# A change to a kernel

A Trainium2 kernel in Tile for eight cores. Each change is traced through the code before it is run; then its result is given, and at the end why.

## The inputs

From the reference program:

~~~python
D_MODEL = 1024
BATCH = 1
SEQ = 512
DEPTH = 1
GRID_W = 64
CTX_LEN = 256
RET_HEADS = 8
RET_QK_DIM = 64
RET_V_DIM = 128
RET_QK_WIDTH = RET_HEADS * RET_QK_DIM
RET_V_WIDTH = RET_HEADS * RET_V_DIM
CHUNK = 128
POOL_WINDOWS = (2, 4, 8, 16)
POOL_GROUPS = len(POOL_WINDOWS)
POOL_GROUP_DIM = 128
POOL_WIDTH = POOL_GROUPS * POOL_GROUP_DIM
D_FF = 2816
CONV_K = 3
N_MOD = 6
LN_EPS = 1e-6
DEEPNORM_ALPHA = (2.0 * DEPTH) ** 0.25
DEEPNORM_BETA = (8.0 * DEPTH) ** -0.25
IN_SIZES = (RET_QK_WIDTH, RET_V_WIDTH, RET_QK_WIDTH, RET_V_WIDTH, POOL_WIDTH, D_MODEL, D_MODEL)
IN_WIDTH = sum(IN_SIZES)
KV_COLS = RET_QK_WIDTH + RET_V_WIDTH
kernel_name = "hybrid_retention_pool_convffn_dit"
_drawn_inputs = setup_float32
def setup_float32(seed: int = 0) -> dict:
    key = jax.random.key(0)
    ks = jax.random.split(key, 24)
    D = D_MODEL
    nrm = lambda k, shape, s: jax.random.normal(k, shape, jnp.float32) * s
    base_logit = jnp.log(2.0 ** (5.0 + jnp.arange(RET_HEADS, dtype=jnp.float32)) - 1.0)
    return {
        "x": nrm(ks[0], (BATCH, SEQ, D), 1.0),
        "c": nrm(ks[1], (BATCH, D), 1.0),
        "ctx": nrm(ks[2], (BATCH, CTX_LEN, D), 1.0),
        "c_ctx": nrm(ks[3], (D,), 1.0),
        "w_ada": nrm(ks[4], (DEPTH, D, N_MOD * D), D ** -0.5),
        "b_ada": nrm(ks[5], (DEPTH, N_MOD * D), 0.02),
        "w_in": nrm(ks[6], (DEPTH, D, IN_WIDTH), D ** -0.5),
        "ret_decay_logit": base_logit[None, None, :] + nrm(ks[7], (DEPTH, 2, RET_HEADS), 0.05),
        "pool_w": nrm(ks[8], (DEPTH, POOL_GROUPS, POOL_GROUP_DIM, POOL_GROUP_DIM), POOL_GROUP_DIM ** -0.5),
        "pool_scale": 1.0 + nrm(ks[9], (DEPTH, POOL_WIDTH), 0.1),
        "w_branch_ret": nrm(ks[10], (DEPTH, RET_V_WIDTH, D), RET_V_WIDTH ** -0.5),
        "w_branch_pool": nrm(ks[11], (DEPTH, POOL_WIDTH, D), POOL_WIDTH ** -0.5),
        "w_out": nrm(ks[12], (DEPTH, D, D), D ** -0.5 * DEEPNORM_BETA),
        "ln1_g": 1.0 + nrm(ks[13], (DEPTH, D), 0.02),
        "ln1_b": nrm(ks[14], (DEPTH, D), 0.02),
        "w_up": nrm(ks[15], (DEPTH, D, 2 * D_FF), D ** -0.5),
        "conv_w": nrm(ks[16], (DEPTH, CONV_K, CONV_K, 2 * D_FF), 1.0 / CONV_K),
        "conv_b": nrm(ks[17], (DEPTH, 2 * D_FF), 0.02),
        "w_down": nrm(ks[18], (DEPTH, D_FF, D), D_FF ** -0.5 * DEEPNORM_BETA),
        "ln2_g": 1.0 + nrm(ks[19], (DEPTH, D), 0.02),
        "ln2_b": nrm(ks[20], (DEPTH, D), 0.02),
    }
def setup_float32(seed=0):
    import zlib
    import numpy as np
    out = dict(_drawn_inputs(seed))
    spreads = {}
    factors = {'b_ada': 2.921,
     'pool_scale': 3.287,
     'ln1_b': 2.749,
     'conv_b': 7.778,
     'ln2_g': 2.834,
     'ln2_b': 2.95}
    for name, (base, spread) in spreads.items():
        noise = np.random.default_rng([zlib.crc32(name.encode()), seed]).standard_normal(out[name].shape)
        drawn = base * np.exp(spread * noise) if base else spread * noise
        out[name] = __import__('jax').numpy.asarray(drawn.astype(out[name].dtype))
    for name, factor in factors.items():
        out[name] = (out[name] * factor).astype(out[name].dtype)
    return out
def setup_inputs():
    return {k: jnp.asarray(v).astype(jnp.bfloat16) for k, v in setup_float32(0).items()}
~~~

## The kernel

This version passes the check below.

~~~python
import math
import numpy as np
from concourse import mybir, bass
DT = mybir.dt.bfloat16
F32 = mybir.dt.float32
A = mybir.AluOpType
AF = mybir.ActivationFunctionType
X = mybir.AxisListType.X
ALPHA = 2.0 ** 0.25
EPS = 1e-6
ALL = ("core_a", "core_b", "hbm")
G = [list(range(8))]
def input_shard_spec():
    return {
        "x": (None, ALL, None),
        "ctx": (None, ALL, None),
        "c": (None, ALL),
        "c_ctx": (ALL,),
        "w_ada": (None, ALL, None),
        "ret_decay_logit": (None, None, ALL),
        "w_branch_ret": (None, None, ALL),
        "w_branch_pool": (None, None, ALL),
        "w_out": (None, ALL, None),
        "w_down": (None, ALL, None),
    }
def band_table():
    t = np.zeros((4, 128, 4, 144), np.float32)
    for g, w in enumerate((2, 4, 8, 16)):
        for i in range(512):
            lo, hi = max(i - w // 2, 0), min(i + w // 2, 512)
            for j in range(lo, hi):
                t[g, j % 128, j // 128, i - 128 * (j // 128) + 8] += 1.0 / (hi - lo)
            t[g, i % 128, i // 128, i % 128 + 8] -= 1.0
    return t
def kernel(tc, ins, outs):
    nc = tc.nc
    out = outs[0]
    bf = mybir.dt.np(DT)
    V, S, P, T, SY = nc.vector, nc.scalar, nc.gpsimd, nc.tensor, nc.sync
    ident_d = nc.inline_tensor(np.eye(128, dtype=np.float32).astype(bf), name="ident_c")
    band_d = nc.inline_tensor(band_table().astype(bf), name="band_c")
    with tc.sbuf_pool(name="sb", bufs=1) as sb, tc.psum_pool(name="ps", bufs=1) as pp, tc.manual_schedule(engines=None):
        cnt = [0]
        share = {"og": "uT", "zgt": "xg", "W0": "cg", "W1": "zg0", "W2": "zg1", "dgw": "sd", "w_": "d1",
                 "act0": "wqkv", "act2": "wg", "m1": "qp", "ta": "xn", "tb": "dd",
                 "mg2": "mg1", "Pb": "D"}
        for q in range(4):
            share[f"ds{q}"], share[f"dr{q}"] = f"ms{q}", f"mr{q}"
        def st(shape, dt=DT, name=None):
            cnt[0] += 1
            name = name or f"t{cnt[0]}"
            return sb.tile(shape, dt, name=name, tag="tag_" + share.get(name, name))
        def bank(i, shape, dt=F32, name=None):
            cnt[0] += 1
            return pp.tile(shape, dt, name=name or f"p{cnt[0]}", tag=f"b{i}")
        def after(inst, dep):
            tc.add_manual_dep(
                inst.ins, dep.ins.name,
                mybir.DependencyInfo(mybir.DependencyClass.Sync, mybir.DependencyReason.DATA),
                reason="load order")
            return inst
        def bc(v, n, axis):
            shp = list(v.shape)
            shp.insert(axis, n)
            return v.unsqueeze(axis).to_broadcast(shp)
        def TS(o, x, s1, op0, s2=None, op1=None):
            if op1 is None:
                return V.tensor_scalar(out=o, in0=x, scalar1=s1, scalar2=None, op0=op0)
            return V.tensor_scalar(out=o, in0=x, scalar1=s1, scalar2=s2, op0=op0, op1=op1)
        def TT(o, x, y, op):
            return V.tensor_tensor(out=o, in0=x, in1=y, op=op)
        def ST(o, x, sc, y, o0, o1):
            return V.scalar_tensor_tensor(out=o, in0=x, scalar=sc, in1=y, op0=o0, op1=o1)
        def act_(o, x, f, **k):
            return S.activation(out=o, in_=x, func=f, **k)
        def mm_(o, l, r, start=True, stop=True, **k):
            return T.matmul(o, lhsT=l, rhs=r, start=start, stop=stop, **k)
        w_in = ins["w_in"][0]
        def col(pid, lo, n):
            return w_in[:, bass.ds(pid * n + lo, n)].rearrange("(k p) c -> p k c", p=128)
        x0 = st([96, 1024], name="x0")
        wada = st([128, 6144], name="wada")
        ident = st([128, 128], name="ident")
        wqkv = st([128, 8, 256], name="wqkv")
        c2 = st([128, 2], name="c2")
        lgt = st([128, 2], name="lgt")
        prm = st([48, 128], name="prm")
        prn = st([20, 128], name="prn")
        wp = st([128, 8, 64], name="wp")
        wg = st([128, 8, 128], name="wg")
        wga = st([128, 8, 128], name="wga")
        wgb = st([128, 8, 128], name="wgb")
        pw4 = st([128, 4, 128], name="pw4")
        wbp = st([128, 4, 128], name="wbp")
        wbr = st([128, 8, 128], name="wbr")
        wo = st([128, 1024], name="wo")
        wup = st([128, 8, 704], name="wup")
        cvr = st([66, 96], name="cvr")
        cbr = st([6, 128], name="cbr")
        gn = st([128, 2, 512], name="gn")
        gn1 = st([128, 2, 512], name="gn1")
        band = st([128, 4, 144], name="band")
        SY.dma_start(out=x0[0:64, :], in_=ins["x"][0])
        SY.dma_start(out=ident[:], in_=ident_d[:])
        P.dma_start(out=x0[64:96, :], in_=ins["ctx"][0])
        SY.dma_start(out=wada[:, 0:2048], in_=ins["w_ada"][0][:, 0:2048])
        S.dma_start(out=c2[:, 0:1], in_=ins["c"][:].rearrange("a p -> p a"))
        S.dma_start(out=c2[:, 1:2], in_=ins["c_ctx"][:].unsqueeze(1))
        S.dma_start(out=lgt[:], in_=ins["ret_decay_logit"][0].rearrange("a b -> b a").to_broadcast([128, 2]))
        S.preload_act_table_set("natural_log_exp_and_others")
        pid = nc.sync.partition_id()
        SY.dma_start(out=wqkv[:, :, 0:64], in_=col(pid, 1536, 64))
        SY.dma_start(out=wqkv[:, :, 64:128], in_=col(pid, 0, 64))
        P.dma_start(out=prm[:], in_=ins["b_ada"][0].rearrange("(m p) -> m p", p=128))
        SY.dma_start(out=prn[0:8, :], in_=ins["ln1_g"][0].rearrange("(m p) -> m p", p=128))
        SY.dma_start(out=prn[8:16, :], in_=ins["ln1_b"][0].rearrange("(m p) -> m p", p=128))
        SY.dma_start(out=prn[16:20, :], in_=ins["pool_scale"][0].rearrange("(m p) -> m p", p=128))
        epsT = st([128, 4], F32, name="epsT")
        V.memset(epsT[:, 0:1], EPS)
        V.memset(epsT[:, 1:2], math.log(0.125))
        o1024 = st([128, 128], name="o1024")
        V.memset(o1024[:], 1.0 / 1024)
        o128 = st([128, 128], name="o128")
        V.memset(o128[:], 1.0 / 128)
        hp = [st([128, 10, 66], name=f"hp{i}") for i in range(2)]
        for i in range(2):
            V.memset(hp[i][:], 0.0)
        V.memset(cbr[:], 0.0)
        strow = st([64, 32], name="strow")
        V.memset(strow[:], 0.0)
        sel = st([5, 128], name="sel")
        dd = st([128, 896], F32, name="dd")
        P.iota(dd[:], pattern=[[1, 896]], base=-384, channel_multiplier=-1, allow_small_or_imprecise_dtypes=True)
        d1 = st([128, 896], F32, name="d1")
        qp = st([64, 2, 512], F32, name="qp")
        P.iota(qp[:, 0, :], pattern=[[1, 512]], base=1, channel_multiplier=0, allow_small_or_imprecise_dtypes=True)
        P.iota(qp[:, 1, :], pattern=[[-1, 512]], base=512, channel_multiplier=0, allow_small_or_imprecise_dtypes=True)
        wpos = st([128, 2, 2], F32, name="wpos")
        P.iota(wpos[:, 0, :], pattern=[[-128, 2]], base=255, channel_multiplier=-1, allow_small_or_imprecise_dtypes=True)
        P.iota(wpos[:, 1, :], pattern=[[128, 2]], base=0, channel_multiplier=1, allow_small_or_imprecise_dtypes=True)
        P.dma_start(out=pw4[:], in_=ins["pool_w"][0].rearrange("g i o -> i g o"))
        pwarm = bank(7, [128, 512], name="pwarm")
        def warm(m):
            for k in range(m):
                mm_(pwarm[:], o1024[:], hp[0][:].rearrange("p a b -> p (a b)")[:, 0:512])
        warm(9)
        stt = st([96, 2, 6], F32, name="stt")
        V.bn_stats(out=stt[:, 0, :], in_=x0[:, 0:512])
        V.bn_stats(out=stt[:, 1, :], in_=x0[:, 512:1024])
        mv = st([96, 2], F32, name="mv")
        V.bn_aggr(out=mv[:], in_=stt[:])
        cs0 = st([128, 2], F32, name="cs0")
        act_(cs0[:], c2[:], AF.Exp, scale=-1.0)
        rstd0 = st([96, 1], F32, name="rstd0")
        act_(rstd0[:], mv[:, 1:2], AF.Ln, bias=epsT[0:96, 0:1])
        act_(rstd0[:], rstd0[:], AF.Exp, scale=-0.5)
        TS(cs0[:], cs0[:], 1.0, A.add)
        V.reciprocal(out=cs0[:], in_=cs0[:])
        cs = st([128, 2], name="cs")
        TT(cs[:], cs0[:], c2[:], A.mult)
        xn = st([96, 1024], name="xn")
        xnT = [st([128, 4, 64], name=f"xnT{h}") for h in range(2)]
        cnT = st([128, 8, 32], name="cnT")
        pT = [bank(h, [128, 4, 96], DT, name=f"pT{h}") for h in range(2)]
        for h in range(2):
            TS(xn[:, 512 * h:512 * h + 512], x0[:, 512 * h:512 * h + 512], mv[:, 0:1], A.subtract, rstd0[:], A.mult)
        lgf = st([128, 2], F32, name="lgf")
        V.tensor_copy(out=lgf[:], in_=lgt[:])
        la = st([128, 2], F32, name="la")
        ST(la[:], lgf[:], -1.0, lgf[:], A.mult, A.min)
        le = st([128, 2], F32, name="le")
        act_(le[:], la[:], AF.Exp)
        act_(le[:], le[:], AF.Ln, bias=1.0)
        pm = bank(2, [128, 16, 2], name="pm")
        for t in range(16):
            mm_(pm[:, t, :], wada[:, 128 * t:128 * t + 128], cs[:])
        for h in range(2):
            for k in range(4):
                T.transpose(pT[h][:, k, :], xn[:, 512 * h + 128 * k:512 * h + 128 * k + 128], ident[0:96, 0:96])
        pmS = st([128, 32], F32, name="pmS")
        ev_p = V.tensor_copy(out=pmS[:], in_=pm[:].rearrange("p a b -> p (a b)"))
        ev_x = [V.tensor_copy(out=xnT[h][:], in_=pT[h][:, :, 0:64]) for h in range(2)]
        for h in range(2):
            ev_c = act_(cnT[:, 4 * h:4 * h + 4, :], pT[h][:, :, 64:96], AF.Copy)
        mg1 = st([128, 8, 32], F32, name="mg1")
        xg = st([128, 8, 8, 64], name="xg")
        cg = st([128, 8, 8, 32], name="cg")
        with tc.collective(replica_groups=G, shared_outs=[mg1[:], xg[:], cg[:]], sems=4) as cc:
            n = cc.remote_dma_broadcast_einops(mg1[:], pmS[:], remote_sem=cc.sems[0], repeat="R p f -> S p R f")
            for h in range(2):
                cc.remote_dma_broadcast_einops(xg[:, 4 * h:4 * h + 4], xnT[h][:], remote_sem=cc.sems[1 + h], repeat="R p k f -> S p k R f")
            cc.wait_inc(cc.sems[0], n, acquire=[mg1[:]])
            cc.wait_inc(cc.sems[1], n, acquire=[xg[:, 0:4]])
            cc.remote_dma_broadcast_einops(cg[:], cnT[:], remote_sem=cc.sems[3], repeat="R p k f -> S p k R f")
            cc.wait_inc(cc.sems[2], n, acquire=[xg[:, 4:8]])
            cc.wait_inc(cc.sems[3], n, acquire=[cg[:]])
        after(SY.dma_start(out=wqkv[:, :, 128:256], in_=col(pid, 512, 128)), ev_p)
        SY.dma_start(out=wg[:], in_=col(pid, 2048, 128))
        SY.dma_start(out=wp[:], in_=col(pid, 3072, 64))
        SY.dma_start(out=wbp[:], in_=ins["w_branch_pool"][0].rearrange("(k p) c -> p k c", p=128))
        SY.dma_start(out=band[:], in_=band_d[bass.ds(pid // 2, 1), :, :, :].rearrange("a p b c -> p (a b) c"))
        SY.dma_start(out=wga[:], in_=col(pid, 3584, 128))
        for i in range(2, 4):
            SY.dma_start(out=wada[:, 2048 * (i - 1):2048 * i], in_=ins["w_ada"][0][:, 2048 * (i - 1):2048 * i])
        SY.dma_start(out=wgb[:], in_=col(pid, 4608, 128))
        SY.dma_start(out=wbr[:], in_=ins["w_branch_ret"][0].rearrange("(k p) c -> p k c", p=128))
        SY.dma_start(out=wo[:], in_=ins["w_out"][0])
        for dy in range(3):
            for h in range(2):
                SY.dma_start(out=cvr[22 * dy + 11 * h:22 * dy + 11 * h + 11, :].rearrange("m (d c) -> m d c", d=3),
                             in_=ins["conv_w"][0][dy][:, bass.ds(pid * 352 + 2816 * h, 352)].rearrange("d (m c) -> m d c", c=32))
        for h in range(2):
            SY.dma_start(out=cbr[3 * h:3 * h + 2, :], in_=ins["conv_b"][0][bass.ds(pid * 352 + 2816 * h, 256)].rearrange("(m c) -> m c", c=128))
            SY.dma_start(out=cbr[3 * h + 2:3 * h + 3, 0:96], in_=ins["conv_b"][0][bass.ds(pid * 352 + 2816 * h + 256, 96)].rearrange("(m c) -> m c", c=96))
        lg = st([128, 4], F32, name="lg")
        ST(lg[:, 0:2], lgf[:], 0.0, le[:], A.min, A.subtract)
        TT(lg[:, 2:3], lg[:, 0:1], lg[:, 1:2], A.add)
        TS(lg[:, 3:4], lg[:, 1:2], -1.0, A.mult)
        V.tensor_scalar(out=d1[:], in0=dd[:], scalar1=0.0, scalar2=None, op0=A.max)
        pX = bank(2, [128, 8, 64], DT, name="pX")
        for k in range(8):
            T.transpose(pX[:, k, :], x0[0:64, 128 * k:128 * k + 128], ident[0:64, 0:64])
        warm(4)
        pP = bank(3, [128, 68], DT, name="pP")
        T.transpose(pP[:, 0:48], prm[:], ident[0:48, 0:48])
        prT = st([128, 48], F32, name="prT")
        V.tensor_copy(out=prT[:], in_=pP[:, 0:48])
        warm(3)
        T.transpose(pP[:, 48:68], prn[:], ident[0:20, 0:20])
        prU = st([128, 20], F32, name="prU")
        lng, lnb = prU[:, 0:8], prU[:, 8:16]
        warm(3)
        D = st([128, 896], F32, name="D")
        mod1 = st([128, 16, 2], F32, name="mod1")
        V.tensor_reduce(out=mod1[:].rearrange("p a b -> p (a b)"), in_=mg1[:].rearrange("p r f -> p f r"), axis=X, op=A.add)
        TT(mod1[:], mod1[:], bc(prT[:, 0:16], 2, 2), A.add)
        TS(mod1[:, 8:16, :], mod1[:, 8:16, :], 1.0, A.add)
        TS(d1[:], d1[:], lg[:, 2:3], A.mult)
        xT = st([128, 8, 64], name="xT")
        act_(xT[:], pX[:], AF.Copy)
        uT = st([128, 8, 512], name="uT")
        ucT = st([128, 8, 256], name="ucT")
        for k in range(8):
            src = xg[:, k, :, :].rearrange("p r f -> p (r f)")
            if k in (3, 6):
                act_(uT[:, k, :], src, AF.Identity, scale=mod1[:, 8 + k, 0:1], bias=mod1[:, k, 0:1])
            else:
                TS(uT[:, k, :], src, mod1[:, 8 + k, 0:1], A.mult, mod1[:, k, 0:1], A.add)
        for k in range(8):
            P.tensor_scalar(out=ucT[:, k, :], in0=cg[:, k, :, :].rearrange("p r f -> p (r f)"),
                            scalar1=mod1[:, 8 + k, 1:2], scalar2=mod1[:, k, 1:2], op0=A.mult, op1=A.add)
        ST(dd[:], dd[:], lg[:, 3:4], d1[:], A.mult, A.add)
        def proj(b, w, name):
            p = bank(b, [128, 512], name=name)
            for k in range(8):
                mm_(p[:], w[:, k, :], uT[:, k, :], start=(k == 0), stop=(k == 7))
            return p
        pq = bank(4, [128, 512], name="pq")
        pk = bank(1, [128, 512], name="pk")
        pv = [bank(5 + i, [128, 2, 128], name=f"pv{i}") for i in range(2)]
        for k in range(8):
            for i, p in enumerate((pq, pk)):
                mm_(p[64 * i:64 * i + 64], wqkv[:, k, 64 * i:64 * i + 64], uT[:, k, :], start=(k == 0), stop=(k == 7), tile_position=(0, 64 * i))
        ppw = bank(7, [128, 4, 128], DT, name="ppw")
        for g in range(4):
            T.transpose(ppw[:, g, :], pw4[:, g, :], ident[:])
        pwT = st([128, 4, 128], name="pwT")
        qT = st([64, 512], name="qT")
        kT = st([64, 512], name="kT")
        act_(qT[:], pq[0:64, :], AF.Copy)
        act_(pwT[:], ppw[:], AF.Copy)
        V.tensor_copy(out=kT[:], in_=pk[64:128, :])
        V.tensor_copy(out=prU[:], in_=pP[:, 48:68])
        act_(D[:], dd[:], AF.Exp, bias=epsT[:, 1:2])
        ST(D[:, 384:512], ident[:], 1.0, D[:, 384:512], A.add, A.mult)
        a_hi = float(np.float32(ALPHA).astype(bf))
        idA = st([128, 2, 128], name="idA")
        act_(idA[:, 0, :], ident[:], AF.Copy, scale=a_hi)
        act_(idA[:, 1, :], ident[:], AF.Copy, scale=ALPHA - a_hi)
        qdec = st([64, 2, 512], name="qdec")
        for b in range(2):
            act_(qdec[:, b, :], qp[:, b, :], AF.Exp, scale=lg[0:64, b:b + 1])
        wc = st([128, 2, 2], F32, name="wc")
        for b in range(2):
            act_(wc[:, b, :], wpos[:, b, :], AF.Exp, scale=lg[:, b:b + 1], bias=epsT[:, 1:2])
        sd = st([128, 4, 512], name="sd")
        pS = [bank(j, [128, 512], name=f"pS{j}") for j in range(4)]
        vm = st([128, 4], F32, name="vm")
        vp = st([128, 4, 128], name="vp")
        for t in range(4):
            for k in range(8):
                mm_(pv[t // 2][:, t % 2, :], uT[:, k, 128 * t:128 * t + 128], wqkv[:, k, 128:256], start=(k == 0), stop=(k == 7))
        for j in range(4):
            mm_(pS[j][:], kT[:, 128 * j:128 * j + 128], qT[:])
        for i in range(2):
            V.tensor_reduce(out=vm[:, 2 * i:2 * i + 2], in_=pv[i][:], axis=X, op=A.add)
        TS(vm[:], vm[:], -1.0 / 128, A.mult)
        TT(sd[:, 0, :], pS[0][:], D[:, 384:896], A.mult)
        for j in range(1, 4):
            TT(sd[:, j, :], pS[j][:], D[:, 384 - 128 * j:896 - 128 * j], A.mult)
        for t in range(4):
            act_(vp[:, t, :], pv[t // 2][:, t % 2, :], AF.Identity, bias=vm[:, t:t + 1])
        qd = st([128, 512], name="qd")
        for b in range(2):
            P.tensor_tensor(out=qd[64 * b:64 * b + 64, :], in0=qT[:], in1=qdec[:, b, :], op=A.mult)
        wbs = st([128, 4, 128], name="wbs")
        for g in range(4):
            TS(wbs[:, g, :], wbp[:, g, :], prU[:, 16 + g:17 + g], A.mult)
        pair = st([128, 2, 64], F32, name="pair")
        for a_ in range(2):
            for b_ in range(2):
                P.tensor_scalar(out=pair[64 * a_:64 * a_ + 64, b_, :], in0=ident[64 * a_:64 * a_ + 64, 64 * a_:64 * a_ + 64],
                                scalar1=0.5, scalar2=None, op0=A.mult)
        mask = st([96, 32], name="mask")
        for d in range(3):
            V.tensor_copy(out=mask[32 * d:32 * d + 32, :], in_=ident[32 * d:32 * d + 32, 32 * d:32 * d + 32])
        V.tensor_copy(out=sel[:], in_=ident[0:5, 4:5].to_broadcast([5, 128]))
        def sigmoid(o, p):
            act_(o[:], p[:], AF.Exp, scale=-1.0)
            act_(o[:], o[:], AF.Ln, bias=1.0)
            act_(o[:], o[:], AF.Exp, scale=-1.0)
        pg = proj(7, wg, "pg")
        tg = st([128, 512], F32, name="tg")
        sigmoid(tg, pg)
        ppn = bank(4, [128, 4, 64], name="ppn")
        for t in range(4):
            for k in range(8):
                mm_(ppn[:, t, :], uT[:, k, 128 * t:128 * t + 128], wp[:, k, :], start=(k == 0), stop=(k == 7))
        pn = st([128, 4, 64], name="pn")
        V.tensor_copy(out=pn[:], in_=ppn[:])
        m8 = st([64, 8, 128], name="m8")
        pm8 = [bank(2 + hh, [64, 4, 128], name=f"pm8{hh}") for hh in range(2)]
        for r in range(8):
            mm_(pm8[r // 4][:, r % 4, :], pwT[:, r // 2, 64 * (r % 2):64 * (r % 2) + 64], wbs[:, r // 2, :])
        for hh in range(2):
            act_(m8[:, 4 * hh:4 * hh + 4, :], pm8[hh][:], AF.Copy)
        pc = [bank(t, [128, 192], name=f"pc{t}") for t in range(2)]
        kd = st([128, 2, 2, 64], name="kd")
        vc = st([128, 2, 128], name="vc")
        for t in range(2):
            for k in range(8):
                mm_(pc[t][:], ucT[:, k, 128 * t:128 * t + 128], wqkv[:, k, 64:256], start=(k == 0), stop=(k == 7))
            TT(kd[:, t, :, :], bc(pc[t][:, 0:64], 2, 1), bc(wc[:, :, t], 64, 2), A.mult)
            V.tensor_copy(out=vc[:, t, :], in_=pc[t][:, 64:192])
        pdf = bank(4, [64, 512], name="pdf")
        for j in range(4):
            lo, mid, hi = 128 * j - 8, 128 * j + 8 if j else 0, min(128 * j + 136, 512)
            if j:
                mm_(pdf[:, lo:mid], pn[:, j, :], band[:, j, 0:16], start=False, stop=False)
            mm_(pdf[:, mid:hi], pn[:, j, :], band[:, j, mid - lo:hi - lo], start=(j == 0), stop=(j == 3))
        df = st([64, 512], name="df")
        ev_df = V.tensor_copy(out=df[:], in_=pdf[:])
        pst = bank(0, [128, 128], name="pst")
        for t in range(2):
            mm_(pst[:], kd[:, t, :, :].rearrange("p a b -> p (a b)"), vc[:, t, :], start=(t == 0), stop=(t == 1))
        sm = st([128, 1], F32, name="sm")
        V.tensor_reduce(out=sm[:], in_=pst[:], axis=X, op=A.add)
        TS(sm[:], sm[:], 1.0 / 128, A.mult)
        sT = st([128, 128], name="sT")
        TS(sT[:], pst[:], sm[:], A.subtract)
        py = [bank(5 + h, [128, 256], name=f"py{h}") for h in range(2)]
        for h in range(2):
            for j in range(4):
                mm_(py[h][:], vp[:, j, :], sd[:, j, 256 * h:256 * h + 256], start=(j == 0), stop=False)
        for h in range(2):
            mm_(py[h][:], sT[:], qd[:, 256 * h:256 * h + 256], start=False, stop=True)
        sg = st([128, 512], F32, name="sg")
        TT(sg[:], tg[:], pg[:], A.mult)
        zl = [st([128, 256], name=f"zl{h}") for h in range(2)]
        zg = [st([128, 8, 256], name=f"zg{h}") for h in range(2)]
        sq = [st([128, 256], name=f"sq{h}") for h in range(2)]
        rs = [st([128, 256], F32, name=f"rs{h}") for h in range(2)]
        z0 = [st([128, 256], F32, name=f"z0{h}") for h in range(2)]
        pvr = [bank((3, 1)[h], [128, 256], name=f"pvr{h}") for h in range(2)]
        pm2 = bank(0, [128, 48], name="pm2")
        for h in range(2):
            act_(sq[h][:], py[h][:], AF.Square)
            TT(z0[h][:], py[h][:], sg[:, 256 * h:256 * h + 256], A.mult)
            mm_(pvr[h][:], o128[:], sq[h][:])
        for h in range(2):
            act_(rs[h][:], pvr[h][:], AF.Ln, bias=epsT[:, 0:1])
            act_(rs[h][:], rs[h][:], AF.Exp, scale=-0.5)
        for t in range(32):
            mm_(pm2[:, t:t + 1], wada[:, 2048 + 128 * t:2176 + 128 * t], cs[:, 0:1])
        pm2S = st([128, 32], F32, name="pm2S")
        act_(pm2S[:], pm2[:, 0:32], AF.Copy)
        ev_z = [TT(zl[h][:], z0[h][:], rs[h][:], A.mult) for h in range(2)]
        dg_ = st([64, 8, 512], name="dg_")
        mg2 = st([128, 8, 32], F32, name="mg2")
        with tc.collective(replica_groups=G, shared_outs=[zg[0][:], zg[1][:], dg_[:], mg2[:]], sems=4) as cc:
            cc.remote_dma_broadcast_einops(dg_[:], df[:], remote_sem=cc.sems[2], repeat="R p f -> S p R f")
            cc.remote_dma_broadcast_einops(mg2[:], pm2S[:], remote_sem=cc.sems[3], repeat="R p f -> S p R f")
            for h in range(2):
                cc.remote_dma_broadcast_einops(zg[h][:], zl[h][:], remote_sem=cc.sems[h], repeat="R p f -> S p R f")
            cc.wait_inc(cc.sems[2], n, acquire=[dg_[:]])
            cc.wait_inc(cc.sems[3], n, acquire=[mg2[:]])
            for h in range(2):
                cc.wait_inc(cc.sems[h], n, acquire=[zg[h][:]])
        def load_up(h):
            return SY.dma_start(out=wup[:, :, 352 * h:352 * h + 352],
                                in_=ins["w_up"][0][:, bass.ds(pid * 352 + 2816 * h, 352)].rearrange("(k p) c -> p k c", p=128))
        after(load_up(0), ev_z[1])
        load_up(1)
        wd = st([128, 3, 1024], name="wd")
        pga = proj(4, wga, "pga")
        ta = st([128, 512], F32, name="ta")
        sigmoid(ta, pga)
        mod2 = st([128, 4, 8], F32, name="mod2")
        m2f = mod2[:].rearrange("p a b -> p (a b)")
        V.tensor_reduce(out=m2f, in_=mg2[:].rearrange("p r f -> p f r"), axis=X, op=A.add)
        TT(m2f, m2f, prT[:, 16:48], A.add)
        TS(mod2[:, 2, :], mod2[:, 2, :], 1.0, A.add)
        g1, sh2, sc2, g2 = (mod2[:, i, :] for i in range(4))
        pgb = proj(7, wgb, "pgb")
        g2r = [st([128, 4, 128], name=f"g2r{hh}") for hh in range(2)]
        for hh in range(2):
            act_(g2r[hh][:], bc(g2[:, 4 * hh:4 * hh + 4], 128, 2), AF.Copy)
        tb = st([128, 512], F32, name="tb")
        sigmoid(tb, pgb)
        pb = bank(1, [128, 512], name="pb")
        for r in range(8):
            mm_(pb[:], m8[:, r, :], dg_[:, r, :], start=(r == 0), stop=(r == 7))
        gp = st([128, 8], F32, name="gp")
        TT(gp[:], lng, sc2, A.mult)
        vec = st([128, 8, 4], name="vec")
        TT(vec[:, :, 0], lnb, sc2, A.mult)
        TS(vec[:, :, 1], sc2, -1.0, A.mult)
        V.tensor_copy(out=vec[:, :, 2], in_=sh2)
        V.tensor_copy(out=vec[:, :, 3], in_=gp[:])
        gq = st([128, 6, 8], F32, name="gq")
        V.memset(gq[:, 0, :], 1.0)
        V.tensor_copy(out=gq[:, 1, :], in_=lng)
        TT(gq[:, 2, :], lng, lng, A.mult)
        ST(gq[:, 3, :], lng, 2.0, lnb, A.mult, A.mult)
        V.tensor_copy(out=gq[:, 4, :], in_=lnb)
        TT(gq[:, 5, :], lnb, lnb, A.mult)
        gqb = st([128, 8, 6], name="gqb")
        gS = st([128, 8, 4], name="gS")
        act_(gS[:], gq[:, 0:4, :].rearrange("p a b -> p b a"), AF.Copy, scale=1.0 / 1024)
        V.tensor_copy(out=gqb[:], in_=gq[:].rearrange("p a b -> p b a"))
        m1 = st([128, 512], F32, name="m1")
        TT(m1[:], tb[:], pb[:], A.mult)
        mm = [st([128, 256], name=f"mm{h}") for h in range(2)]
        m2 = [st([128, 256], F32, name=f"m2{h}") for h in range(2)]
        pr = [bank(5 + h, [128, 256], name=f"pr{h}") for h in range(2)]
        for h in range(2):
            for r in range(8):
                mm_(pr[h][:], wbr[:, r, :], zg[h][:, r, :], start=(r == 0), stop=(r == 7))
        for h in range(2):
            c = slice(256 * h, 256 * h + 256)
            TT(m2[h][:], ta[:, c], pr[h][:], A.mult)
            ev_m = TT(mm[h][:], m1[:, c], m2[h][:], A.add)
            if h == 0:
                after(SY.dma_start(out=wd[:, 0:2, :], in_=ins["w_down"][0][0:256, :].rearrange("(t p) c -> p t c", p=128)), ev_m)
                SY.dma_start(out=wd[0:96, 2, :], in_=ins["w_down"][0][256:352, :])
        ms = [st([128, 8, 2, 64], name=f"ms{q}") for q in range(4)]
        mr = [st([128, 2, 8, 64], name=f"mr{q}") for q in range(4)]
        zs = [st([128, 2, 64], name=f"zs{q}") for q in range(4)]
        zgt = st([128, 8, 8, 64], name="zgt")
        z1 = st([128, 8, 64], name="z1")
        zq = st([128, 8, 64], name="zq")
        stl = st([32, 64], name="stl")
        stg = st([32, 8, 64], name="stg")
        cw = st([4, 704], name="cw")
        with tc.collective(replica_groups=G, shared_outs=[m[:] for m in mr] + [zgt[:], stg[:]], sems=9) as cc:
            px = {}
            def mix(f, h):
                if h == 0:
                    px[f] = bank((1, 2, 3, 4, 0, 7, 1, 2)[f], [128, 512], name=f"px{f}")
                mm_(px[f][:, 256 * h:256 * h + 256], wo[:, 128 * f:128 * f + 128], mm[h][:])
            for f in range(4):
                mix(f, 0)
            pmn = bank(5, [128, 6], name="pmn")
            for k in range(8):
                mm_(pmn[:], o1024[:], gqb[:, k, :], start=(k == 0), stop=(k == 7))
            mn = st([128, 8], F32, name="mn")
            V.tensor_copy(out=mn[:, 0:6], in_=pmn[:])
            ST(mn[:, 6:7], mn[:, 4:5], mn[:, 4:5], mn[:, 5:6], A.mult, A.subtract)
            TS(mn[:, 6:7], mn[:, 6:7], -1.0, A.mult, EPS, A.add)
            TS(mn[:, 7:8], mn[:, 4:5], -2.0, A.mult)
            for f in range(4):
                mix(f, 1)
            for q in range(4):
                for e in range(2):
                    f = 2 * q + e
                    if f > 3:
                        mix(f, 0)
                        mix(f, 1)
                    src = px[f][:].rearrange("p (s t) -> p s t", s=8)
                    if e:
                        TS(ms[q][:, :, e, :], src, g1[:, f:f + 1], A.mult)
                    else:
                        act_(ms[q][:, :, e, :], src, AF.Copy, scale=g1[:, f:f + 1])
                cc.remote_dma_broadcast_einops(mr[q][:], ms[q][:], remote_sem=cc.sems[q], rearrange="R p S e f -> S p e R f")
            for q in range(4):
                cc.wait_inc(cc.sems[q], n, acquire=[mr[q][:]])
            pcv = bank(6, [128, 72], DT, name="pcv")
            T.transpose(pcv[0:96, 0:66], cvr[:], ident[0:66, 0:66])
            T.transpose(pcv[:, 66:72], cbr[:], ident[0:6, 0:6])
            cvT = st([96, 66], name="cvT")
            V.tensor_copy(out=cvT[:], in_=pcv[0:96, 0:66])
            cvb = st([128, 6], F32, name="cvb")
            V.tensor_copy(out=cvb[:], in_=pcv[:, 66:72])
            dgw = st([96, 3, 22, 32], name="dgw")
            def diag(dy):
                TT(dgw[:, dy], bc(mask[:], 22, 1), bc(cvT[:, 22 * dy:22 * dy + 22], 32, 2), A.mult)
            diag(0)
            def zred(q):
                pz = pzs[q]
                for r in range(8):
                    mm_(pz[:], ident[:], mr[q][:, :, r, :], start=False, stop=(r == 7))
                f = slice(2 * q, 2 * q + 2)
                TT(zs[q][:], pz[:], bc(gp[:, f], 64, 2), A.mult)
                act_(z1[:, f, :], pz[:], AF.Copy)
                act_(zq[:, f, :], z1[:, f, :], AF.Square)
                cc.remote_dma_broadcast_einops(zgt[:, f], zs[q][:], remote_sem=cc.sems[4 + q], repeat="R p k f -> S p k R f")
            pzs = [bank((5, 6, 4, 7)[q], [128, 2, 64], name=f"pz{q}") for q in range(4)]
            tl = [(0, 128), (128, 128), (256, 96)]
            pct = bank(3, [128, 6, 4], name="pct")
            ctS = st([128, 6, 4], name="ctS")
            def rank1(idx):
                t, h = idx // 2, idx % 2
                o, n_ = tl[t]
                for k in range(8):
                    mm_(pct[0:n_, idx, :], wup[:, k, 352 * h + o:352 * h + o + n_], vec[:, k, :], start=(k == 0), stop=(k == 7))
            def rank1_end():
                pcw = bank(3, [4, 704], DT, name="pcw")
                V.tensor_copy(out=ctS[:, 0:4, :], in_=pct[:, 0:4, :])
                V.tensor_copy(out=ctS[0:96, 4:6, :], in_=pct[0:96, 4:6, :])
                for idx in range(6):
                    t, h = idx // 2, idx % 2
                    o, n_ = tl[t]
                    T.transpose(pcw[:, 352 * h + o:352 * h + o + n_], ctS[0:n_, idx, :], ident[0:n_, 0:n_])
                return pcw
            def zstart(q):
                for i in range(2):
                    mm_(pzs[q][:], idA[:, i, :], xT[:, 2 * q:2 * q + 2, :], start=(i == 0), stop=False)
            for idx in range(4):
                rank1(idx)
            g2b = []
            for hh in range(2):
                pg2 = bank((7, 0)[hh], [128, 512], name=f"pg2{hh}")
                for k in range(4):
                    mm_(pg2[:, 128 * k:128 * k + 128], g2r[hh][:, k, :], ident[:])
                g2b.append(st([128, 512], name=f"g2b{hh}"))
                act_(g2b[hh][:], pg2[:], AF.Copy)
            zstart(0)
            zstart(1)
            zred(0)
            zred(1)
            for q in range(2, 4):
                zstart(q)
                zred(q)
            diag(1)
            diag(2)
            for q in range(4):
                cc.wait_inc(cc.sems[4 + q], n, acquire=[zgt[:, 2 * q:2 * q + 2]])
            def wscale(hh, t):
                n_ = 128 if t < 2 else 96
                w = wd[0:n_, t, 512 * hh:512 * hh + 512]
                P.tensor_tensor(out=w, in0=w, in1=g2b[hh][0:n_, :], op=A.mult)
            for t in range(3):
                wscale(0, t)
            wscale(1, 0)
            W = [st([96, 4, 660], name=f"W{i}") for i in range(3)]
            act = [st([128, 512], name=f"act{t}") for t in range(3)]
            gact = {}
            order = [(t, h) for t in range(3) for h in range(2)]
            ph = {}
            def up(idx, ks=range(8)):
                t, h = order[idx]
                o, n_ = tl[t]
                if ks[0] == 0:
                    ph[idx] = bank(idx % 4, [128, 8, 64], name=f"ph{idx}")
                phf = ph[idx][0:n_].rearrange("p a b -> p (a b)")
                for k in ks:
                    mm_(phf, wup[:, k, 352 * h + o:352 * h + o + n_], zgt[:, k].rearrange("p r f -> p (r f)"), start=(k == 0), stop=False)
            def up_end(idx):
                t, h = order[idx]
                o, n_ = tl[t]
                phf = ph[idx][0:n_].rearrange("p a b -> p (a b)")
                mm_(phf, cw[:, 352 * h + o:352 * h + o + n_], stg[0:4].rearrange("p a b -> p (a b)"), start=False, stop=True)
                hb, Wb = hp[idx % 2], W[idx % 3]
                TT(hb[0:n_, 1:9, 1:65], ph[idx][0:n_], Pb[0:n_], A.mult)
            def copies(idx):
                t, h = order[idx]
                n_ = tl[t][1]
                hb, Wb = hp[idx % 2], W[idx % 3]
                hf = hb[:].rearrange("p a b -> p (a b)")
                i = 0
                for j in range(n_ // 32):
                    for d in range(3):
                        o_, i_ = Wb[32 * d:32 * d + 32, j, 0:658], hf[32 * j:32 * j + 32, d:d + 658]
                        if i % 4 == 1:
                            act_(o_, i_, AF.Copy)
                        elif i % 4 == 2 and idx in (0, 1, 2, 3, 4):
                            P.tensor_copy(out=o_, in_=i_)
                        else:
                            V.tensor_copy(out=o_, in_=i_)
                        i += 1
            def conv(idx):
                t, h = order[idx]
                o, n_ = tl[t]
                pc_ = bank(5 + idx % 2, [128, 8, 64], name=f"pc{idx}")
                for dy in range(3):
                    for j in range(n_ // 32):
                        rhs = W[idx % 3][:, j, 0:660].rearrange("p (a b) -> p a b", b=66)[:, dy:dy + 8, 0:64]
                        mm_(pc_[32 * j:32 * j + 32], dgw[:, dy, 11 * h + 4 * t + j, :], rhs,
                            start=(dy == 0), stop=(dy == 2), tile_position=(0, 32 * j))
                pcf = pc_[0:n_].rearrange("p a b -> p (a b)")
                if h == 0:
                    gact[t] = st([128, 512], name=f"gact{t}")
                    act_(gact[t][0:n_], pcf, AF.Gelu_apprx_tanh, bias=cvb[0:n_, t:t + 1])
                else:
                    ST(act[t][0:n_], pcf, cvb[0:n_, 3 + t:4 + t], gact[t][0:n_], A.add, A.mult)
            for idx in range(4, 6):
                rank1(idx)
            up(0, range(4))
            pst1 = bank(4, [128, 2, 4], name="pst1")
            for i, src in enumerate((z1, zq)):
                for k in range(8):
                    for hh in range(2):
                        mm_(pst1[64 * hh:64 * hh + 64, i, :], src[:, k, :], gS[:, k, :], start=(k == 0), stop=(k == 7), tile_position=(0, 64 * hh))
            up(0, range(4, 8))
            pcw = rank1_end()
            up(1, range(5))
            sv = st([128, 8], F32, name="sv")
            V.tensor_copy(out=sv[:], in_=pst1[:].rearrange("p a b -> p (a b)"))
            mu, S2, Q0, Q1 = (sv[:, i:i + 1] for i in (0, 2, 4, 6))
            w_ = st([128, 12], F32, name="w_")
            nmu, a, b2, Fv, vr, E, na, l1, s, sinv, s2, s2inv = (w_[:, i:i + 1] for i in range(12))
            TS(nmu, mu, -1.0, A.mult)
            ST(vr, mu, nmu, Q0, A.mult, A.add)
            act_(l1, vr, AF.Ln, bias=epsT[:, 0:1])
            act_(s, l1, AF.Exp, scale=-0.5)
            act_(sinv, l1, AF.Exp, scale=0.5)
            ST(w_[:, 1:4], mn[:, 1:4], nmu, sv[:, 1:4], A.mult, A.add)
            TT(E, S2, b2, A.add)
            TS(na, a, -1.0, A.mult)
            ST(E, E, nmu, Q1, A.mult, A.add)
            ST(Fv, a, mn[:, 7:8], Fv, A.mult, A.add)
            ST(E, a, na, E, A.mult, A.add)
            ST(E, E, s, Fv, A.mult, A.add)
            act_(E, E, AF.Ln, scale=s, bias=mn[:, 6:7])
            act_(s2inv, E, AF.Exp, scale=0.5)
            act_(s2, E, AF.Exp, scale=-0.5)
            act_(cw[:], pcw[:], AF.Copy)
            S.preload_act_table_set("gelu_apprx_tanh_and_others")
            V.tensor_copy(out=strow[:, 3:4], in_=nmu[0:64])
            V.tensor_copy(out=strow[:, 0:1], in_=sinv[0:64])
            ST(strow[:, 1:2], sinv[0:64], mn[0:64, 4:5], a[0:64], A.mult, A.add)
            TT(strow[:, 2:3], sinv[0:64], s2inv[0:64], A.mult)
            TT(strow[:, 4:5], s[0:64], s2[0:64], A.mult)
            prow = bank(5, [32, 64], DT, name="prow")
            T.transpose(prow[:], strow[:], ident[0:64, 0:64])
            ev_st = V.tensor_copy(out=stl[:], in_=prow[:])
            cc.remote_dma_broadcast_einops(stg[:], stl[:], remote_sem=cc.sems[8], repeat="R p f -> S p R f")
            cc.wait_inc(cc.sems[8], n, acquire=[stg[:]])
        up(1, range(5, 8))
        up(2, range(3))
        for hh in range(2):
            for i in range(2):
                after(SY.dma_start(out=gn1[64 * hh:64 * hh + 64, i, :], in_=ins[("ln1_g", "ln1_b")[i]][0:1, 512 * hh:512 * hh + 512].to_broadcast([64, 512])), ev_st)
                SY.dma_start(out=gn[64 * hh:64 * hh + 64, i, :], in_=ins[("ln2_g", "ln2_b")[i]][0:1, 512 * hh:512 * hh + 512].to_broadcast([64, 512]))
        Pb = st([128, 8, 64], F32, name="Pb")
        pPb = bank(7, [128, 512], name="pPb")
        mm_(pPb[:], sel[:], stg[0:5].rearrange("p a b -> p (a b)"))
        act_(Pb[:].rearrange("p a b -> p (a b)"), pPb[:], AF.Copy)
        up_end(0)
        up_end(1)
        for t in range(1, 3):
            wscale(1, t)
        copies(0)
        copies(1)
        up(2, range(3, 8))
        up_end(2)
        up(3, range(4))
        conv(0)
        copies(2)
        up(3, range(4, 8))
        conv(1)
        up_end(3)
        copies(3)
        up(4)
        up_end(4)
        ptk = bank(4, [128, 512], DT, name="ptk")
        axn = st([128, 512], name="axn")
        xnn = st([128, 512], F32, name="xnn")
        for k in range(8):
            hh = k // 4
            T.transpose(ptk[64 * hh:64 * hh + 64, 128 * (k % 4):128 * (k % 4) + 128], z1[:, k, :], ident[:], tile_position=(0, 64 * hh))
        conv(2)
        copies(4)
        TS(xnn[:], ptk[:], nmu, A.add, s, A.mult)
        up(5)
        up_end(5)
        copies(5)
        conv(3)
        P.tensor_tensor(out=xnn[:], in0=xnn[:], in1=gn1[:, 0, :], op=A.mult)
        P.tensor_tensor(out=xnn[:], in0=xnn[:], in1=gn1[:, 1, :], op=A.add)
        P.tensor_scalar(out=axn[:], in0=xnn[:], scalar1=ALPHA, scalar2=None, op0=A.mult)
        ds_ = [st([128, 8, 128], name=f"ds{q}") for q in range(4)]
        dr = [st([128, 8, 128], name=f"dr{q}") for q in range(4)]
        pz2 = [bank((7, 0)[h], [128, 256], name=f"pz2{h}") for h in range(2)]
        st2 = st([128, 2, 6], F32, name="st2")
        pdb = {(0, 0): 2, (0, 1): 0, (1, 0): 3, (1, 1): 4, (2, 0): 1, (2, 1): 5, (3, 0): 6, (3, 1): 2}
        pd = {}
        def down(q, ts, es=(0, 1)):
            for e in es:
                if (q, e) not in pd:
                    pd[q, e] = bank(pdb[q, e], [128, 4, 128], name=f"pd{q}{e}")
                for rr in range(4):
                    r = 4 * e + rr
                    for t in ts:
                        n_ = tl[t][1]
                        for hh in range(2):
                            mm_(pd[q, e][64 * hh:64 * hh + 64, rr, :], act[t][0:n_, 64 * r:64 * r + 64],
                                wd[0:n_, t, 512 * hh + 128 * q:512 * hh + 128 * q + 128],
                                start=(t == 0 and rr == 0), stop=(t == 2 and rr == 3), tile_position=(0, 64 * hh))
        with tc.collective(replica_groups=G, shared_outs=[d[:] for d in dr], sems=4) as cc:
            def send(q):
                V.tensor_copy(out=ds_[q][:, 0:4, :], in_=pd[q, 0][:])
                act_(ds_[q][:, 4:8, :], pd[q, 1][:], AF.Copy)
                cc.remote_dma_broadcast_einops(dr[q][:], ds_[q][:], remote_sem=cc.sems[q], rearrange="R p S f -> S p R f")
                cc.wait_inc(cc.sems[q], n, acquire=[dr[q][:]])
            def reduce_(q):
                o = pz2[q // 2][:, 128 * (q % 2):128 * (q % 2) + 128]
                mm_(o, ident[:], axn[:, 128 * q:128 * q + 128], start=True, stop=False)
                for r in range(8):
                    mm_(o, ident[:], dr[q][:, r, :], start=False, stop=(r == 7))
                if q % 2:
                    V.bn_stats(out=st2[:, q // 2, :], in_=pz2[q // 2][:])
            down(0, (0,))
            conv(4)
            down(1, (0,))
            down(0, (1,))
            down(1, (1,))
            conv(5)
            down(2, (0, 1))
            for q in range(3):
                down(q, (2,))
                send(q)
            down(3, (0, 1, 2))
            send(3)
            for q in range(2):
                reduce_(q)
            S.preload_act_table_set("natural_log_exp_and_others")
            for q in range(2, 4):
                reduce_(q)
        mv2 = st([128, 2], F32, name="mv2")
        V.bn_aggr(out=mv2[:], in_=st2[:])
        ST(mv2[:, 1:2], mv2[:, 0:1], mv2[:, 0:1], mv2[:, 1:2], A.mult, A.add)
        pmv = bank(6, [128, 2], name="pmv")
        mm_(pmv[:], pair[:].rearrange("p a b -> p (a b)"), mv2[:])
        fin = st([128, 4], F32, name="fin")
        V.tensor_copy(out=fin[:, 0:2], in_=pmv[:])
        act_(fin[:, 2:3], fin[:, 0:1], AF.Square)
        TS(fin[:, 1:2], fin[:, 1:2], EPS, A.add)
        act_(fin[:, 2:3], fin[:, 2:3], AF.Ln, scale=-1.0, bias=fin[:, 1:2])
        act_(fin[:, 2:3], fin[:, 2:3], AF.Exp, scale=-0.5)
        oc = [st([128, 256], F32, name=f"oc{h}") for h in range(2)]
        for h in range(2):
            c = slice(256 * h, 256 * h + 256)
            ST(oc[h][:], pz2[h][:], fin[:, 0:1], gn[:, 0, c], A.subtract, A.mult)
        on = [st([128, 256], name=f"on{h}") for h in range(2)]
        og = st([128, 8, 512], name="og")
        with tc.collective(replica_groups=G, shared_outs=[og[:]], sems=2) as cc:
            for h in range(2):
                c = slice(256 * h, 256 * h + 256)
                ST(on[h][:], oc[h][:], fin[:, 2:3], gn[:, 1, c], A.mult, A.add)
                cc.remote_dma_broadcast_einops(og[:, :, c], on[h][:], remote_sem=cc.sems[h], repeat="R p f -> S p R f")
            for h in range(2):
                cc.wait_inc(cc.sems[h], n, acquire=[og[:, :, 256 * h:256 * h + 256]])
        for h in range(2):
            for hh in range(2):
                (SY if hh else S).dma_start(out=out[0].rearrange("(r t) (h k c) -> h k t r c", t=64, h=2, k=2)[hh, h],
                                            in_=og[64 * hh:64 * hh + 64, :, 256 * h:256 * h + 256])
~~~

## The check

Each version is built for the chip and then run in the instruction-level simulator with its race detector on. The run must end, and the outputs must be finite and agree with the reference within bounds. A version can fail by a data race, a semaphore race, a deadlock, NaN or inf, wrong values, a read of memory that it has not written, or a refusal by the build. The simulator fills memory that was never written with NaN and refuses most reads of bytes that still belong to an earlier tile. Tile gives a tile its slot at its first write; tiles of one tag take their slots in the order in which the code first writes them, while other ready work may be reordered; a deadlock over slots is found when the kernel is built.

## Change 1, to the kernel above

~~~diff
--- before.py
+++ after.py
@@ -1,6 +1,8 @@
 import math
 import numpy as np
 from concourse import mybir, bass
+from concourse.libnrt import PhysicalAddress, logical_to_physical_core_id
+from concourse.kernels.custom_comms.operand import get_peer_info
 DT = mybir.dt.bfloat16
 F32 = mybir.dt.float32
 A = mybir.AluOpType
@@ -768,9 +770,16 @@
             for h in range(2):
                 c = slice(256 * h, 256 * h + 256)
                 ST(on[h][:], oc[h][:], fin[:, 2:3], gn[:, 1, c], A.mult, A.add)
-                cc.remote_dma_broadcast_einops(og[:, :, c], on[h][:], remote_sem=cc.sems[h], repeat="R p f -> S p R f")
-            for h in range(2):
-                cc.wait_inc(cc.sems[h], n, acquire=[og[:, :, 256 * h:256 * h + 256]])
+            for arm in tc.SwitchCoreId([mybir.EngineType.Pool], n=128):
+                rank = arm.logical % 8
+                at = [PhysicalAddress.from_phys(logical_to_physical_core_id(arm.logical - rank + r)) for r in range(8)]
+                for h in range(2):
+                    cc.remote_dma(og[:, rank, 256 * h:256 * h + 256], on[h][:], remote_sem=cc.sems[h], pid=at[0].pnc,
+                                  routing_id=at[0].rid, dma_engine_mask=get_peer_info(arm.pa, at[0]).peer_dma_mask)
+                if rank == 0:
+                    inc = sum(bin(get_peer_info(a, at[0]).peer_dma_mask).count("1") for a in at)
+                    for h in range(2):
+                        cc.wait_inc(cc.sems[h], inc, acquire=[og[:, :, 256 * h:256 * h + 256]])
         for h in range(2):
             for hh in range(2):
                 (SY if hh else S).dma_start(out=out[0].rearrange("(r t) (h k c) -> h k t r c", t=64, h=2, k=2)[hh, h],
~~~

### Trace

1. Hunk by hunk.
   - Hunk 1 imports `PhysicalAddress`, `logical_to_physical_core_id` and `get_peer_info`. No buffer is touched.
   - Hunk 2 removes two broadcasts of `on[h]` into `og[:, :, c]` and two unconditional waits `cc.wait_inc(cc.sems[h], n, acquire=...)`. It adds a `SwitchCoreId` on Pool with 128 arms. Each arm issues two `cc.remote_dma` calls into `og[:, rank, 256*h:256*h+256]` with `pid=at[0].pnc`, and only the arms with `rank == 0` hold the two waits.
   - Buffers touched: `og` (tag of `uT`), `on0`, `on1`. Semaphores: `cc.sems[0]`, `cc.sems[1]`. No PSUM bank and no pool size changes.

2. The arms. For logical 0, `rank` = 0 and `at` covers logical 0..7. For logical 5, `rank` = 5 and `arm.logical - rank` = 0, so `at[0]` is again logical 0. For logical 127, `rank` = 7 and `at[0]` is logical 120. With eight cores in `G = [list(range(8))]`, every core sends to logical 0. Core 0 sends to itself.

3. Shapes. `og` is [128, 8, 512] bf16. For h=0, rank 3, the destination is `og[:, 3, 0:256]`, [128, 256]. The source `on[0]` is [128, 256] bf16. For h=1 the columns are 256..511. Over ranks 0..7 and h 0..1 the sixteen blocks tile `og` exactly once on core 0. The blocks are disjoint, so the eight senders do not overwrite each other. The old layout `S p R f` put source rank R in the same axis, so the slot index agrees.

4. Does the source exist before the send? `ST(on[h][:], oc[h][:], ...)` for both h now precedes the switch, inside the collective. The sends read `on[h]` through tracked tiles, so the Vector write is ordered before the Pool sends. Both `on` tiles have their own tags and no later writer.

5. Semaphore count on core 0. Each sender uses the mask `get_peer_info(arm.pa, at[0]).peer_dma_mask`. The wait sums `bin(...).count("1")` over `get_peer_info(a, at[0])` for the eight members. That is the same mask per sender, so if a remote DMA posts one increment per engine in its mask, the total equals `inc`. The body of `remote_dma` is not printed; the increment per engine is left open. The Trainium skill says that participating DMA engines each post one strongly ordered increment after their data, which is consistent with a popcount. Each h has its own semaphore, so increments for h=1 cannot fill the wait for h=0.

6. Semaphore on cores 1..7. Their `cc.sems` get no increments in this collective, as no DMA names them as target, and their arms hold no wait. Could a core wait for something that never arrives? The removed waits are exactly those that would have hung there. No hang shows on this path.

7. Slot hand-over. `og` is in `share` as `"og": "uT"`, so its bytes are those of `uT`, also [128, 8, 512] bf16, 8192 bytes per partition. Readers of `uT` end with `pga` and `pgb`, far earlier. The collective declares `shared_outs=[og[:]]`, so a sender has to know that core 0 has released the slot; the old broadcast relied on the same declaration, whose handshake body is not printed. Nothing printed writes `uT` late, so no stale writer is left on core 0.

8. Who writes `og` on cores 1..7? In the old version, each core's `og` was filled by eight broadcasts (`"R p f -> S p R f"`, S being every destination), and each core acquired it through `cc.wait_inc`. In the new version the only writes to `og` are the `remote_dma` calls, all carrying `pid=at[0].pnc`. On core 5 no instruction, local or remote, writes a byte of `og`.

9. Who reads `og` on cores 1..7? The loop after the collective is unchanged and stands outside the switch:
   `(SY if hh else S).dma_start(out=out[0]..., in_=og[64 * hh:64 * hh + 64, :, 256 * h:256 * h + 256])`.
   It has no rank condition. With h = 0..1 and hh = 0..1, four DMAs run on every core. On core 5 the first, h=0 hh=0, reads partitions 0..63, all eight ranks, columns 0..255.

10. What do those bytes hold on core 5? `uT[:, k, :]` was written by Vector and Scalar from `xg`, and nothing has touched that slot since. Thus the bytes still carry the modulated input of an earlier tile. Could another line make them `og`'s? The acquire that claimed `og` is inside `if rank == 0:`, so core 5 never executes it. Declaring `shared_outs` writes no data. No memset of `og` is printed. So the read is of bytes that still belong to `uT`, and the check states that it refuses most such reads.

11. If that ownership test were not to fire there, the same four DMAs would store `uT` values to `out` on seven cores. Those values are finite but not the block's output. Whether only core 0's `out` is compared is not printed; if only that one is compared, the intent of the change would survive.

12. Ordering on core 0. The output DMAs on Activation and SP read `og` after the `acquire` waits on Pool in the rank 0 arm. Tile tracks the dependency through the tile `og`, and the wait precedes the end of the switch. No race shows there.

13. Remaining engine rules. `on` and `og` are in SBUF, and DMA may reach SBUF. No DMA transpose (`transpose=True`) is in the kernel, so the hazard of crossbar transposes beside remote writes does not arise.

14. Weighing. Core 0 appears complete in layout and count. On cores 1..7 the four output DMAs read an `og` that no core writes, in a slot last owned by `uT`, and this holds on every schedule. It is met before any comparison of outputs. The forecast is a refused read of another tile's data; the remaining doubt is whether the ownership test treats `shared_outs` as a claim on the bytes and whether only core 0's output counts.

Verdict before the run: it reads memory that it has not written, or goes out of bounds (chance of passing: 30 in 100).

### Result

The version read memory that it had not written, or went out of bounds.

~~~text
concourse.bass_interp.WorkerFailure: Worker process crashed during simulation: 3 (exit code 1), 6 (exit code 1)
Worker 3 raised RuntimeError: Attempt to read data for sbuf tensor og_1546 (id: 168) accessed memory that's potentially conflicting with
- uT_308 (line 54, id: 61)
(The other workers' errors are in this exception's `raised`, and on stderr.)
~~~

## Trying a fix

Steps 8 to 10 found this. Worker 3 reads `og_1546` (id 168) while its bytes belong to `uT_308` (line 54, id 61); worker 6 also crashed. One cure is to run the unconditional output DMAs only where `og` arrives, in the rank 0 arm, on that switch's Pool engine.

~~~diff
--- before.py
+++ after.py
@@ -781,6 +781,6 @@
                     for h in range(2):
                         cc.wait_inc(cc.sems[h], inc, acquire=[og[:, :, 256 * h:256 * h + 256]])
-        for h in range(2):
-            for hh in range(2):
-                (SY if hh else S).dma_start(out=out[0].rearrange("(r t) (h k c) -> h k t r c", t=64, h=2, k=2)[hh, h],
-                                            in_=og[64 * hh:64 * hh + 64, :, 256 * h:256 * h + 256])
+                    for h in range(2):
+                        for hh in range(2):
+                            P.dma_start(out=out[0].rearrange("(r t) (h k c) -> h k t r c", t=64, h=2, k=2)[hh, h],
+                                        in_=og[64 * hh:64 * hh + 64, :, 256 * h:256 * h + 256])
~~~

Only the core that receives all sixteen blocks now reads `og`, and each read inside the arm waits for that arm's announced count. The new risks are that the check compares `out` on the other seven cores, which now stays unwritten, and that plain Pool DMAs inside a switch arm within the collective meet a build rule. The first risk weighs most, because the original kernel stored the whole output on every core. Chance of passing: 62 in 100.

The patched version passed the check.

The run confirms that the store is accepted once it sits in the rank 0 arm. It passes with `out` never written on ranks 1 to 7; the patched version was not run on a chip. The patch cures the fault and keeps the gather. It gives up issuing the four stores from SP and Activation. A later switch on those two engines would be another place.

## Why change 1 failed

The check's own rule decides: most reads of bytes that still belong to an earlier tile are refused, the output stores' reads of `og` among them. Before the change, the repeat broadcasts filled `og` on all eight cores ahead of the same four stores.

On a chip the read itself would not fault; ranks 1 to 7 would store old `uT` values to their `out`.

The trace in hindsight. Steps 8 to 10 decided it.

Step 6 puts the hang in the wrong place in "The removed waits are exactly those that would have hung there": `cc.wait_inc` executes nothing by default; it declares a count that later accesses of the acquired buffer, and the kernel's end, wait for. Had the waits stayed on ranks 1 to 7, the output reads would have hung. Step 12's "`acquire` waits on Pool" is false for the same reason: the output reads themselves wait. Step 10's "so core 5 never executes it" rests on the same error: no core executes the acquire, and after the join the reads on every core wait for the largest count over the arms, to which the join pads ranks 1 to 7. Step 6 overlooks that padding. Step 8's "eight broadcasts" should be sixteen, two from each of eight cores.

Step 5 left the increment per engine open and step 7 the hand-over; the patched version keeps both lines and passes. The failed run settles one doubt of step 14: `shared_outs` claims no bytes for the checker. The patched version stores nothing on ranks 1 to 7 and passes, which indicates that rank 0's output suffices for the check.

To carry over. When an all-to-all broadcast becomes a send to one core, check every reader of the destination that still runs on the other cores, and what its slot holds there: an earlier tile's bytes, or bytes that were never written.
